# A change to a kernel

A Trainium2 kernel in raw Bass. Each change is traced through the code before it is run; then its result is given, and at the end why.

## The inputs

From the reference program:

~~~python
D_MODEL = 1024
BATCH = 1
SEQ = 512
DEPTH = 2
DEC_BATCH = 8
DEC_SEQ = 1
PAST_LEN = 4096
PAGE_SIZE = 128
N_A_LAYERS = DEPTH // 2
N_B_LAYERS = DEPTH - N_A_LAYERS
N_DENSE = (DEPTH + 1) // 2
N_MOE = DEPTH // 2
DN_HEADS = 6
DN_DK = 128
DN_DV = 128
DN_QK_DIM = DN_HEADS * DN_DK
DN_V_DIM = DN_HEADS * DN_DV
CONV_W = 4
CONV_DIM = 2 * DN_QK_DIM + DN_V_DIM
CHUNK = 64
MLA_HEADS = 6
Q_LORA = 384
KV_LORA = 256
QK_NOPE = 128
QK_ROPE = 64
V_HEAD = 128
ROPE_THETA = 10000.0
Q_BLOCK = 128
MLA_SCALE = (QK_NOPE + QK_ROPE) ** -0.5
N_MEM = 256
MEM_HEADS = 4
MEM_HD = 64
MEM_DIM = MEM_HEADS * MEM_HD
MIX_WIDTH = DN_V_DIM + MEM_DIM
IN_A = CONV_DIM + DN_V_DIM + 2 * DN_HEADS + MEM_DIM
IN_B = Q_LORA + MEM_DIM
D_FF = 2816
N_EXPERTS = 8
TOP_K = 2
D_FF_E = 1408
EPS = 1e-6
kernel_name = "yoco_gdn_mla_memory_decoder_step"
F32 = jnp.float32
~~~

The reference program's inputs, by name, type and shape:

~~~text
x_prompt: float32 [1, 512, 1024]
x_sample: float32 [8, 1, 1024]
cache_mem_k: float32 [2, 8, 256, 4, 64]
cache_mem_v: float32 [2, 8, 256, 4, 64]
cache_ckv: float32 [320, 128, 256]
cache_kpe: float32 [320, 128, 64]
state_delta: float32 [1, 8, 6, 128, 128]
state_conv: float32 [1, 8, 3, 2304]
page_table: int32 [8, 32]
mem_prompt: float32 [1, 256, 1024]
g_mix: float32 [2, 1024]
g_ffn: float32 [2, 1024]
g_final: float32 [1024]
w_in_a: float32 [1, 1024, 3340]
conv_w: float32 [1, 4, 2304]
a_log: float32 [1, 6]
dt_bias: float32 [1, 6]
g_onorm: float32 [1, 128]
w_in_b: float32 [1, 1024, 640]
g_qlora: float32 [1, 384]
w_q_b: float32 [1, 384, 1152]
g_kv: float32 [1024]
w_kv_a: float32 [1024, 320]
g_ckv: float32 [256]
w_uk: float32 [256, 6, 128]
w_uv: float32 [256, 6, 128]
g_mem: float32 [2, 1024]
w_mem_kv: float32 [2, 1024, 512]
w_out: float32 [2, 1024, 1024]
w_gate: float32 [1, 1024, 2816]
w_up: float32 [1, 1024, 2816]
w_down: float32 [1, 2816, 1024]
w_router: float32 [1, 1024, 8]
we_gate: float32 [1, 8, 1024, 1408]
we_up: float32 [1, 8, 1024, 1408]
we_down: float32 [1, 8, 1408, 1024]
~~~

## The kernel

This version passes the check below. Parts that the changes do not touch are left out, as marked.

~~~python
from contextlib import ExitStack
import concourse.bass as bass
from concourse import mybir
F32 = mybir.dt.float32
F32R = mybir.dt.float32r
U8 = mybir.dt.uint8
I32 = mybir.dt.int32
ALU = mybir.AluOpType
ACT = mybir.ActivationFunctionType
X = mybir.AxisListType.X
P = 128
D = 1024
KT = D // P
S = 512
NB = 8
T = S + NB
HALF = T // 2
HALVES = [(0, HALF), (HALF, T)]
NT = S // P
H = 6
HD = 128
CW = 4
QKV = 3 * H
CONV = QKV * HD
IN_A = CONV + H * HD + 2 * H + 256
MEM = 256
# ... lines 27 to 29 left out
KV = 256
ROPE = 64
QH = HD + ROPE
QHP = KV + ROPE
# ... lines 34 to 37 left out
PAGES = 32
GP = 8
NG = PAGES // GP
GROUPS = NB * NG
PSLOTS = 8
CHUNKS = GROUPS // 2
# ... lines 44 to 50 left out
GC = GP * QB
WS = 11
DS = 4
DENSE_WS = 8
GU_HIGH, D_HIGH = WS - DENSE_WS, 2
DENSE_USES = [len(range(s, 2 * FB, DENSE_WS)) for s in range(WS)]
# ... lines 57 to 65 stand in the diff
EX_LOADS = 2 * EX_PAIRS + 1
EX_AHEAD = 4
SS_AT = (NT + 1) * NE
# ... lines 69 to 77 left out
LENGTH_AT = [4, 6, 8, 10, 12, 14, 16] + [QKV + i for i in range(2 * H - 7)]
# ... lines 79 to 86 left out
YPARTS = [(0, 6 * P), (6 * P, D)]
# ... lines 88 to 90 left out
def build(nc, a, o):
    (y_prompt, y_sample, p_delta, p_conv, p_ckv, p_kpe, p_mem_k, p_mem_v, s_delta, s_conv, s_ckv, s_kpe) = o
    with ExitStack() as ctx:
# ... lines 94 to 100 left out
        def rounded(name, shape, over, at=0):
            return nc.alloc_sbuf_tensor_at(name, [P] + list(shape), F32R, offset=base[over] + at)[:]
# ... lines 103 to 106 left out
        hT = fixed("hT", [P, KT, T])
# ... lines 108 to 173 left out
        assert taken[0] <= shared, taken
# ... lines 175 to 181 left out
        assert taken[0] <= 600
        BGT = rstd[0:2 * H, :]
        arena_bytes = 102960
        arena = fixed("arena", [P, arena_bytes // 4])
        def place(at, *shape):
            n = 1
            for s in shape:
                n *= s
            assert at % 4 == 0 and at + 4 * n <= arena_bytes, (at, shape)
            v = arena[:, at // 4:at // 4 + n]
            if len(shape) == 2:
                v = v.rearrange("p (a b) -> p a b", a=shape[0])
            if len(shape) == 3:
                v = v.rearrange("p (a b c) -> p a b c", a=shape[0], b=shape[1])
            return v, at + 4 * n
        xtok, q = place(0, 5, D)
        gtok, q = place(q, D)
        cvtok, q = place(q, CONV)
        mtok, q = place(q, 2, D)
# ... lines 201 to 207 stand in the diff
        gdn0 = q
        U, q = place(q, 2, UW + 1)
        Y, q = place(q, 2, CONVW)
# ... lines 211 to 218 left out
        cout, _ = place(q, 2, 512)
        EG, q = place(q, S)
        DT, q = place(q, S)
        t1, _ = place(q, S)
# ... lines 223 to 233 stand in the diff
        d_ring, q = place(D_RING, DS, FB * P)
        def placed(name, q, *shape):
            _, end = place(q, *shape)
            return rounded(name, shape, "arena", q), end
        actH, q = placed("actH", 0, FB, T)
        actL, q = placed("actL", q, FB, T)
        hH, q = placed("hH", q, KT, T)
        hL = rounded("hL", [KT, T], "hT")
        d_high, q = placed("d_high", q, D_HIGH, FB * P)
        sg, q = place(q, 2, T)
        down_sum, q = place(q, 2, HALF)
        assert q <= D_RING
        square0, _ = place(0, KT, T)
        stream0, _ = place(FB * T * 4, KT, T)
        square1, _ = place(2 * FB * T * 4, KT, T)
        gu_high = rounded("gu_high", [GU_HIGH, KT, P], "w_ring", DENSE_WS * KT * P * 4)
        w_low = rounded("w_low", [WS, KT, P], "w_ring")
        d_low = rounded("d_low", [DS, FB * P], "arena", D_RING)
        xtok2, q = place(0, 5, D)
        gfin, q = place(q, D)
        back, _ = place(q, 10, D)
        htok, _ = place(q, 5, D)
        eact, q = placed("eact", q, FB, 2, SLOTS)
        eh, q = placed("eh", q, KT, 2, SLOTS)
# ... lines 258 to 260 left out
        yrow, q = place(q, 2, D)
        hrow, q = place(q, 2, D)
# ... lines 263 to 266 left out
        gu_at = [("arena", q + i * pair) for i in range(EX_SLOTS - 1)] + [("memkT", 0)]
        gu_slots = [both(f"gu_pair{i}", [KT, 2 * P], over, at) for i, (over, at) in enumerate(gu_at)]
        down_slots = [both(f"down_pair{i}", [FB, 2 * P], "w_ring", i * FB * 2 * P * 4) for i in range(EX_DOWN)]
        assert q % 32 == 0 and q + (EX_SLOTS - 1) * pair <= arena_bytes and EX_DOWN * FB * 2 == WS * KT
        ex_high = [rounded(f"ex_high{i}", [FB * P], "xT", i * FB * P * 4) for i in range(EX_HIGH)]
# ... lines 272 to 275 left out
        assert EX_HIGH * FB * P + (EX_OUT + 3) * SLOTS <= 2 * KT * T and base["hT"] == base["xT"] + KT * T * 4
        mq1, q = place(0, 2, T)
        after_mq1 = q
# ... lines 279 to 283 left out
        assert q - after_mq1 >= 4 * (TSLOTS - 1) * GP * QHP
# ... lines 285 to 288 left out
        mla0 = q
# ... lines 290 to 293 left out
        sq1, q = place(q, 3, T)
        rot, q = place(q, T)
# ... lines 296 to 302 stand in the diff
        Pa, q = place(q, NT, S)
        PTa, q = place(q, NT, S)
        page_slots, after_pages = place(mla0, PSLOTS - NG, GP * QHP)
        q = after_pages
        turned_last, after_pages = place(q, GP * QHP)
# ... lines 308 to 315 stand in the diff
        ring_slots = w_ring.rearrange("p s k c -> p (s k c)")[:, 0:NG * GP * QHP].rearrange("p (s c) -> p s c", s=NG)
        EARLY = NG // 2
        keys1 = w_ring.rearrange("p s k c -> p (s k c)")[:, EARLY * GP * QHP:EARLY * GP * QHP + NB * 2 * MEM].rearrange("p (n t c) -> p n t c", n=NB, t=2)
        assert EARLY * GP * QHP + NB * 2 * MEM <= NG * GP * QHP
        Wq = w_ring.rearrange("p s k c -> p (s k c)")[:, NG * GP * QHP:NG * GP * QHP + 2 * (CB + RB) * QB].rearrange("p (s c) -> p s c", s=2)
        assert NG * GP * QHP + 2 * (CB + RB) * QB <= WS * KT * P
# ... lines 322 to 325 left out
        def mem_space(at):
            Pm, q = place(at, 2, NT, MEM)
            PTm, q = place(q, 2, 2, S)
            prod, q = place(q, 2, MEM)
            Vb, q = place(q, NB, 2, MEM)
# ... lines 331 to 334 left out
        probs = [[qkv[:, 14 + 2 * i + t // 2, t % 2 * MEM:(t % 2 + 1) * MEM] for t in range(NT)] for i in range(2)]
        Pm1, PTm1, prod1, Vb1 = mem_space(mla0)
# ... lines 337 to 342 left out
        w_loaded = [sem(f"w_loaded{i}") for i in range(WS)]
        w_used = [sem(f"w_used{i}") for i in range(WS)]
# ... lines 345 to 361 left out
        h_ready = sem("h_ready")
# ... lines 363 to 377 left out
        samp_ready = sem("samp_ready")
# ... lines 379 to 423 left out
        h_high = sem("h_high")
        h_split = sem("h_split")
# ... lines 426 to 442 left out
        groups_used = sem("groups_used")
# ... lines 444 to 465 left out
        w_turn = [0]
        w_order = []
        loops = {}
        split_at = []
        loops["split_skip"] = 0
        top_user = {}
# ... lines 472 to 487 left out
        def filled(eng, key):
            b, _, s, v = result[key]
            eng.wait_ge(s, v)
            return bank[b]
        def bank_of(key):
            return bank[result[key][0]]
        def freed(eng, key):
            b, n, _, _ = result[key]
            eng.wait_ge(bank_free[b], n + 1)
        def weights_block(pe, key, rhs, spans, before=None):
            s = w_turn[0] % WS
            w_turn[0] += 1
            n = w_uses[s]
            w_uses[s] += 1
            w_order.append((key, s, n))
            pe.wait_ge(w_loaded[s], 16 * (n + 1))
            out = [claim(pe, (key, i), (w_used[s], n + 1)) for i in range(len(spans))]
            for kt in range(KT):
                if before is not None:
                    before(kt)
                for i, (lo, hi) in enumerate(spans):
                    mm = pe.matmul(out[i][:, 0:hi - lo], w_ring[:, s, kt, :], rhs[:, kt, lo:hi],
                                   start=(kt == 0), stop=(kt == KT - 1))
            mm.then_inc(w_used[s], 1)
        def split_parts(n):
            s, _, t, _ = split_at[n]
# ... lines 514 to 519 left out
        def block_used(eng, e, m, back=0):
            f0, w0, d0 = loops["dense"]
            if m < 2 * FB:
                s = m % DENSE_WS
                eng.wait_ge(w_used[s], e * DENSE_USES[s] + w0[s] + m // DENSE_WS + 1 - back * DENSE_USES[s])
# ... lines 525 to 545 left out
        def expert_loaded(eng, p, m):
            w0, d0, _ = loops["ex_loads"]
            if m < 2 * FB:
                j, _ = gu_load(m)
# ... lines 550 to 556 left out
        def expert_done(eng, p, m, back=0):
            eng.wait_ge(high_free, p * BLOCKS + (EX_HIGH + m + 1 - back * BLOCKS))
        block = ctx.enter_context(nc.Block())
        @block.tensor
        def _(pe):
# ... lines 562 to 569 left out
            def split_block(key, s, t, x_high, x_low, ready=None, late_ready=None):
                n, u = len(split_at), w_uses[s]
                w_uses[s] += 1
                w_order.append((key, s, u))
                split_at.append((s, u, t, top_user.get(t)))
                top_user[t] = s, u
                low, top = w_low[:, s], w_low[:, t]
                pe.wait_ge(split, n + 1 + loops["split_skip"])
                outs = [claim(pe, (key, i), (w_used[s], u + 1))[:, 0:HALF] for i in range(2)]
                for kt in range(KT):
                    if ready is not None:
                        ready(kt)
                    highs = [x_high[:, kt, lo:hi] for lo, hi in HALVES]
                    lows = [x_low[:, kt, lo:hi] for lo, hi in HALVES]
                    if late_ready is None:
                        mm = product(outs, low[:, kt, :], top[:, kt, :], lows, highs, kt == 0, kt == KT - 1)
                    else:
                        for out, x in zip(outs, highs):
                            pe.matmul(out, top[:, kt, :], x, start=(kt == 0), stop=False)
                        for out, x in zip(outs, highs):
                            pe.matmul(out, low[:, kt, :], x, start=False, stop=False)
                if late_ready is not None:
                    for kt in range(KT):
                        late_ready(kt)
                        for out, (lo, hi) in zip(outs, HALVES):
                            mm = pe.matmul(out, top[:, kt, :], x_low[:, kt, lo:hi], start=False, stop=(kt == KT - 1))
                mm.then_inc(w_used[s], 1)
# ... lines 597 to 663 left out
            for l in range(2):
                pe.wait_ge(mnT_ready, KT * (l + 1))
                for blk in range(4):
                    weights_block(pe, ("kv", l, blk), mnT[:, l], [(0, MEM)])
# ... lines 668 to 688 left out
                    mm = pe.matmul(b[0:n, t * n_cols:(t + 1) * n_cols], rstd[:, t * P:t * P + n], lane_of[:, 0:n_cols],
                                   start=True, stop=True)
                mm.then_inc(full(key), 1)
# ... lines 692 to 698 stand in the diff
                    i = LENGTH_AT.index(blk)
                    pe.wait_ge(l2_sq, i + 1)
                    for hf, (lo, hi) in enumerate(HALVES):
# ... lines 702 to 723 left out
            pe.wait_ge(cnew_ready, QKV)
            for g in range(5):
                n = min(4, QKV - 4 * g)
                b = claim(pe, ("cn", g))
                for j in range(n):
# ... lines 729 to 737 stand in the diff
            b = claim(pe, "skt")
            for h in range(H):
                mm = pe.matmul(b[rows_at(h), h // 4 * P:(h // 4 + 1) * P], qkv[:, H + h, T - QB:T], ident, start=True, stop=True)
# ... lines 741 to 744 left out
            def sample_reads(h):
                s = loops["state_slots"][h]
                b = claim(pe, "sk", pinned=7) if h == 0 else bank[7]
                pe.wait_ge(decayed, h + 1)
                for n in range(NB):
# ... lines 750 to 752 left out
                    if n == NB - 2:
                        mm.then_inc(w_used[s], 1)
# ... lines 755 to 886 left out
            def mem_out_rows(l, j):
# ... lines 888 to 895 left out
                mm.then_inc(full(("mo", l, j)), 1)
# ... lines 897 to 961 left out
            def dense_mixer(name, parts):
# ... lines 963 to 967 left out
                for e in range(parts):
                    for k in range(2 * FB):
                        s = k % DENSE_WS
                        _, low, top = block_parts(k)
                        pe.wait_ge(split, SPLIT_DENSE + e * BLOCKS + k + 1)
# ... lines 973 to 975 left out
                        for kt in range(KT):
                            if e == 0 and k == 0:
                                pe.wait_ge(h_split, PARTS_DENSE + kt + 1)
# ... lines 979 to 985 left out
                        mm.then_inc(w_used[s], 1)
                    pe.wait_ge(act_split, e * 2 * FB + 2 * FB + 1)
                    for i in range(KT):
                        _, low, top = block_parts(2 * FB + i)
                        pe.wait_ge(split, SPLIT_DENSE + e * BLOCKS + 2 * FB + i + 1)
# ... lines 991 to 1036 left out
            def mixed(kt):
                if kt < H:
                    pe.wait_ge(on_done, kt + 1)
                else:
                    freed(pe, ("mo", 0, 1))
                    pe.wait_ge(samp_ready, 1)
# ... lines 1043 to 1054 left out
            def kv_stream(kt):
                pe.wait_ge(h_ready, 2 * KT + kt + 1)
# ... lines 1057 to 1066 left out
            for blk in range(5):
                weights_block(pe, ("b", blk), stream1, HALVES, (lambda kt: pe.wait_ge(h_ready, 3 * KT + kt + 1)) if blk == 0 else None)
# ... lines 1069 to 1127 left out
            for h in range(H):
# ... lines 1129 to 1141 left out
                mm.then_inc(full(("ao", h)), 1)
# ... lines 1143 to 1196 left out
            for c in range(CHUNKS + 2):
# ... lines 1198 to 1204 left out
                for blk in range(CB + RB):
                    if c < CHUNKS:
# ... lines 1207 to 1211 left out
                    if 1 <= c <= CHUNKS and blk == 1:
                        largest_in_row(c - 1)
                    if 1 <= c <= CHUNKS and blk == 4:
# ... lines 1215 to 1217 left out
                if 1 <= c <= CHUNKS:
                    v = c - 1
                    pv = claim(pe, ("pv", v), (groups_used, 2 * v + 2), pinned=6 + v % 2)
                    for i in range(2 * GP):
                        values, _ = page_slot(2 * v + i // GP)
                        t, g = i % GP, i % 4
                        if t == 0:
                            pe.wait_ge(pexpT_ready, 2 * v + i // GP + 1)
                        mm = pe.matmul(pv[g * QB:(g + 1) * QB, 0:KV], pexpT[:, v % 2, i * QB:(i + 1) * QB],
                                       values[:, t * KV:(t + 1) * KV], start=(i < 4), stop=(i >= 2 * GP - 4))
                        if t == GP - 1:
                            mm.then_inc(groups_used, 1)
            lanes[0] = 8
            pe.wait_ge(olat_ready, NB)
            b = claim(pe, "ov")
            for h in range(H):
                for ct in range(2):
# ... lines 1235 to 1241 stand in the diff
            turn[0] = 0
            for hf in range(2):
                claim(pe, (("part", NORM_FFN1), hf), pinned=4 + hf)
# ... lines 1245 to 1247 left out
            def lane_parts(kt0):
                square_pair(NORM_FFN1, square2, kt0, 3 * KT + 5)
# ... lines 1250 to 1257 stand in the diff
            lanes[0] = 8
            turn[0] = 0
# ... lines 1260 to 1311 left out
            with pe.Fori(0, PASSES) as p:
                with pe.If(p < n_passes):
                    for m in range(2 * FB):
# ... lines 1315 to 1317 left out
                        _, low, top = expert_parts(m)
                        pe.wait_ge(split, p * BLOCKS + split0 + m + 1)
# ... lines 1320 to 1335 left out
                    for i in range(KT):
                        bk = 4 + i % 2
                        j, half = divmod(i, 2)
                        _, low, top = expert_parts(2 * FB + i)
                        pe.wait_ge(split, p * BLOCKS + split0 + 2 * FB + i + 1)
# ... lines 1341 to 1350 left out
        def _(dve):
# ... lines 1352 to 1356 left out
            def weights_low(n, skip=0):
                raw_block, low, top = split_parts(n)
                dve.wait_ge(high, skip + n + 1)
                dve.tensor_tensor(low, raw_block, top.bitcast(F32), ALU.subtract).then_inc(split, 1)
            def stream_low(low, src, top, nth):
                dve.wait_ge(h_high, nth + 1)
                dve.tensor_tensor(low, src, top.bitcast(F32), ALU.subtract).then_inc(h_split, 1)
            def norm(i, g, nth, new=True):
# ... lines 1365 to 1367 left out
                for kt in range(KT):
                    dve.scalar_tensor_tensor(out=hT[:, kt, :], in0=xT[:, kt, :], scalar=gains[:, kt, GAIN[g]:GAIN[g] + 1],
                                             in1=rstd, op0=ALU.mult, op1=ALU.mult).then_inc(h_ready, 1)
# ... lines 1371 to 1377 left out
            for l in range(2):
                for kt in range(KT):
                    b = filled(dve, ("memT", kt // 2))
                    dve.tensor_scalar(mnT[:, l, kt, :], b[:, (kt % 2) * MEM:(kt % 2 + 1) * MEM],
# ... lines 1382 to 1386 left out
            dve.tensor_copy(convw.rearrange("p a b -> p (a b)"), b[:, 0:QKV * 28]).then_inc(free("convw"), 1)
            for kt in range(KT):
                b = filled(dve, ("xT", kt))
                dve.tensor_copy(xT[:, kt, 0:S], b).then_inc(free(("xT", kt)), 1)
            b = filled(dve, "xTs")
# ... lines 1392 to 1398 stand in the diff
            link(dve.tensor_scalar(page_f, page_f, float(P // GP), run, ALU.mult, ALU.add))
            dve.tensor_copy(page_rows, page_f).then_inc(page_rows_ready, 1)
# ... lines 1401 to 1434 left out
            for blk in range(QKV):
# ... lines 1436 to 1441 left out
                for j in range(CW):
                    tap = convw[:, blk, 24 + j:25 + j]
                    if j == 0:
                        dve.tensor_scalar(y, u[:, 0:CONVW], tap, None, ALU.mult).then_inc(conv_y, 1)
                    else:
# ... lines 1447 to 1452 stand in the diff
                    gate_values()
                if blk == 4:
# ... lines 1455 to 1457 left out
                if blk - 2 in LENGTH_AT:
                    unit_length(LENGTH_AT.index(blk - 2))
# ... lines 1460 to 1465 stand in the diff
            dve.tensor_reduce(mask8, ident.rearrange("p (g k) -> p k g", k=QB)[:, QB - NB:QB, :], X, ALU.add)
            dve.tensor_tensor(qkp, qkv[:, 0:H, S:T], qkv[:, H:2 * H, S:T], ALU.mult).then_inc(qk_prod, 1)
# ... lines 1468 to 1480 left out
            for grp in range(2):
# ... lines 1482 to 1530 left out
                for c in range(NT):
                    cc = slice(c * P, (c + 1) * P)
                    for i, h in enumerate(heads):
                        b = filled(dve, ("o", h, c))
                        dve.tensor_copy(hT[:, h, cc], b[:, 0:P]).then_inc(free(("o", h, c)), 1)
# ... lines 1536 to 1547 left out
                if grp == 0:
# ... lines 1549 to 1554 left out
                    dve.tensor_tensor(hT[:, 0:H, S:T], sa, read[:, :, :, 0], ALU.add).then_inc(free("sk"), 1)
# ... lines 1556 to 1572 left out
            def mem_keys(l, n):
                _, _, Kb, prod, _ = mem_bufs[l]
# ... lines 1575 to 1591 left out
            def mem_sample_out(l):
# ... lines 1593 to 1601 left out
                dve.engine_nop().then_inc(samp_ready, 1)
# ... lines 1603 to 1622 left out
            def head_norm(h):
                for hf, (lo, hi) in enumerate(HALVES):
                    key = ("onr", h, hf)
                    b = filled(dve, key)
                    dve.tensor_tensor(hT[:, h, lo:hi], hT[:, h, lo:hi], b[:, 0:HALF], ALU.mult).then_inc(free(key), 1)
# ... lines 1628 to 1630 left out
            def to_stream(dst, kt, g):
                dve.tensor_scalar(dst[:, kt, :], xT[:, kt, :], gains[:, kt, GAIN[g]:GAIN[g] + 1], None, ALU.mult).then_inc(h_ready, 1)
            def low_stream(kt):
                dve.wait_ge(h_high, PARTS_DENSE + kt + 1)
                dve.tensor_tensor(hL[:, kt, :], stream0[:, kt, :], hH[:, kt, :].bitcast(F32), ALU.subtract).then_inc(h_split, 1)
# ... lines 1636 to 1639 left out
            def low_part(n):
                raw_block, low, top = block_parts(n % BLOCKS)
                dve.wait_ge(high, SPLIT_DENSE + n + 1)
# ... lines 1643 to 1819 left out
            def turn_rope(G):
# ... lines 1821 to 1823 left out
                _, kpe = page_slot(G)
                dve.transpose(turned[G % TSLOTS][:, GP * KV:GP * QHP], kpe)
            def turn_part(G, part):
                at = slice(part * GP * KV // 2, (part + 1) * GP * KV // 2)
                ckv, _ = page_slot(G)
# ... lines 1829 to 1835 left out
            for c in range(CHUNKS + 2):
# ... lines 1837 to 1867 left out
                if 1 <= c <= CHUNKS:
# ... lines 1869 to 1874 left out
                if 2 * c + 2 < GROUPS:
                    turn_part(2 * c + 2, 1)
                if 1 <= c <= CHUNKS:
# ... lines 1878 to 1881 left out
                if 2 * c + 3 < GROUPS:
# ... lines 1883 to 1885 left out
                if c >= 3 and c % 2:
# ... lines 1887 to 1896 left out
                    freed(dve, ("pvT", done))
                    for ct in range(2):
# ... lines 1899 to 1915 stand in the diff
                freed(dve, (("o", 1, blk), 1))
                to_stream(stream2, blk, NORM_FFN1)
            def over(v):
                return v.unsqueeze(2).to_broadcast([P, 5, NE])
            dve.memset(rtok, 1.0).then_inc(h_ready, 1)
# ... lines 1921 to 1923 left out
            dve.reciprocal(rtok, rtok).then_inc(h_ready, 1)
            dve.wait_ge(h_ready, 5 * KT + 2)
# ... lines 1926 to 1976 left out
            f0, _, _ = loops["experts"]
            split0 = SPLIT_EX
            per = EXPERT_USES
            for g in range(4):
                dve.wait_ge(h_high, PARTS_EX + g + 1)
# ... lines 1982 to 1993 left out
            with dve.Fori(0, PASSES) as p:
                with dve.If(p < n_passes):
                    def low_part(m):
                        raw_block, low, top = expert_parts(m)
                        dve.wait_ge(high, p * BLOCKS + split0 + m + 1)
# ... lines 1999 to 2017 left out
                    for g in range(4):
                        dve.wait_ge(h_high, p * 4 + PARTS_EX + 4 + g + 1)
# ... lines 2020 to 2048 left out
        def _(act):
# ... lines 2050 to 2057 left out
            def weights_high(n):
                s, u, _, before = split_at[n]
                raw_block, _, top = split_parts(n)
                act.wait_ge(w_loaded[s], 16 * (u + 1))
                if before is not None:
                    act.wait_ge(w_used[before[0]], before[1] + 1)
                act.activation(top, raw_block, ACT.Copy).then_inc(high, 1)
            def stream_high(top, src):
                act.activation(top, src, ACT.Copy).then_inc(h_high, 1)
            def squares(ready):
                for kt in range(KT):
                    ready(kt)
                    act.activation(hT[:, kt, :], xT[:, kt, :], ACT.Square).then_inc(sq_done, 1)
# ... lines 2071 to 2078 left out
            def stream_rms(i):
                parts(("part", i))
                rms(i, QB * D)
# ... lines 2082 to 2086 left out
            act.activation(memss, memss, ACT.Sqrt, bias=epst[:, 0:1], scale=1.0 / D).then_inc(mem_sq, 1)
            freed(act, "xTs")
            squares(lambda kt: None)
            for l in range(2):
# ... lines 2091 to 2094 left out
                for t in range(2):
                    b = filled(act, ("mtok", l, t))
                    act.activation(mkt[:, l, t, :], b[:, 0:MEM], ACT.Copy)
# ... lines 2098 to 2104 stand in the diff
                y = Y[:, blk % 2, :]
                act.activation(qkv[:, blk, 0:S], y[:, 0:S], ACT.Silu).then_inc(qkv_ready, 1)
                act.activation(qkv[:, blk, S:T], y[:, S + 3::CW], ACT.Silu).then_inc(qkv_ready, 1)
            def l2_root(blk):
# ... lines 2109 to 2111 left out
                for hf, (lo, hi) in enumerate(HALVES):
                    b = filled(act, ("l2", blk, hf))
                    act.activation(nr0[:, blk % 2, lo:hi], b[:, 0:HALF], ACT.Sqrt, bias=epst[:, 1:2] if q else epst[:, 0:1],
# ... lines 2115 to 2120 stand in the diff
                        act.wait_ge(conv_y, CW * (blk - 1))
                        act.wait_ge(cnew_ready, blk - 1)
                    copy(keys[0], u[:, 3:3 + HALF])
# ... lines 2124 to 2126 left out
                elif blk < QKV + H:
                    for hf, (lo, hi) in enumerate(HALVES):
                        copy(keys[hf], zs[:, blk - QKV, lo:hi], func=ACT.Silu)
                else:
                    for hf, (lo, hi) in enumerate(HALVES):
                        copy(keys[hf], mq0[:, blk - QKV - H, lo:hi])
# ... lines 2133 to 2139 left out
                if 1 <= blk <= QKV:
                    silu(blk - 1)
                if blk - 1 in LENGTH_AT:
                    l2_root(LENGTH_AT.index(blk - 1))
                if blk + 1 in LENGTH_AT:
                    i = LENGTH_AT.index(blk + 1)
# ... lines 2146 to 2164 left out
            act.wait_ge(conv_y, CW * QKV)
            act.wait_ge(cnew_ready, QKV)
            act.wait_ge(qkv_ready, 2 * QKV)
            def decay(h):
                s = loops["state_slots"][h]
                act.wait_ge(w_loaded[s], 16 * (loops["ring_before"][s] + 1))
# ... lines 2171 to 2174 left out
            def mask_keys(part):
                s = loops["mask_slots"][part]
                act.wait_ge(w_used[s], loops["ring_before"][s])
# ... lines 2178 to 2240 left out
            def mem_queries(l):
                b = filled(act, ("mqs", l))
                act.activation(mqst[0:NB, :], b[0:NB, 0:MEM], ACT.Copy).then_inc(free(("mqs", l)), 1)
# ... lines 2244 to 2263 left out
            def high_part(n):
                f0, w0, d0 = loops["dense"]
                e, m = divmod(n, BLOCKS)
                raw_block, _, top = block_parts(m)
                if m < 2 * FB:
                    s = m % DENSE_WS
                    act.wait_ge(w_loaded[s], e * 16 * DENSE_USES[s] + 16 * (w0[s] + m // DENSE_WS + 1))
# ... lines 2271 to 2275 left out
                if n < GU_HIGH:
                    s = DENSE_WS + (n + 1) % GU_HIGH
                    act.wait_ge(w_used[s], w0[s])
# ... lines 2279 to 2296 left out
            def square_of(dst, kt, nth):
                act.wait_ge(h_ready, nth + kt + 1)
                act.activation(dst[:, kt, :], xT[:, kt, :], ACT.Square).then_inc(sq_done, 1)
            freed(act, ("ds", H - 1, NT - 1))
            for h in range(H):
                act.activation(sqb[:, h, :], hT[:, h, :], ACT.Square).then_inc(on_sq, 1)
# ... lines 2303 to 2320 left out
            for kt in range(KT):
# ... lines 2322 to 2324 left out
                act.wait_ge(h_ready, KT + kt + 1)
                act.activation(hH[:, kt, :], stream0[:, kt, :], ACT.Copy).then_inc(h_high, 1)
# ... lines 2327 to 2348 left out
            for h in range(H):
# ... lines 2350 to 2359 left out
                copy(("ao", h), hT[:, h, 0:S])
# ... lines 2361 to 2364 left out
            for c in range(CHUNKS):
# ... lines 2366 to 2381 left out
                for half in range(2):
                    for a in range(QUAD):
                        src = pturn[half * QB:(half + 1) * QB, c % 2, :].rearrange("k (t a h) -> k t a h", t=GP, a=QUAD)[:, :, a, :]
# ... lines 2385 to 2408 stand in the diff
            for hf, (lo, hi) in enumerate(HALVES):
                copy((("part", NORM_FFN1), hf), rstd2[:, lo:hi])
            parts("rt_part")
            act.wait_ge(h_ready, 5 * KT + 1)
            b = filled(act, "rt")
            act.activation(rtok[:, 0:NT], b[:, SS_AT:SS_AT + 2 * NT:2], ACT.Sqrt, bias=epst[:, 0:1], scale=1.0 / (QB * D))
            act.activation(rtok[0:NB, NT:NT + 1], b[0:NB, SS_AT + 2 * NT:SS_AT + 2 * NT + 1], ACT.Sqrt, bias=epst[0:NB, 0:1],
                           scale=1.0 / (QB * D)).then_inc(sq_done, 1)
# ... lines 2417 to 2419 left out
            act.wait_ge(h_ready, 5 * KT + 2)
# ... lines 2421 to 2427 left out
            for g in range(4):
                b = filled(act, ("hx", g))
                act.activation(ehH[:, 2 * g:2 * g + 2, :], b[:, 0:2 * SLOTS].rearrange("p (a b) -> p a b", a=2), ACT.Copy).then_inc(h_high, 1)
# ... lines 2431 to 2439 left out
            with act.Fori(0, PASSES) as p:
                with act.If(p < n_passes):
                    def high_part(m):
                        raw_block, _, top = expert_parts(m)
                        expert_loaded(act, p, m)
                        act.wait_ge(high_free, p * BLOCKS + m + 1)
# ... lines 2446 to 2461 left out
                    for g in range(4):
                        act.wait_ge(hx, p * 4 + 4 + g + 1)
                        act.activation(ehH[:, 2 * g:2 * g + 2, :], bank[6 + g % 2][:, 0:2 * SLOTS].rearrange("p (a b) -> p a b", a=2),
                                       ACT.Copy).then_inc(h_high, 1)
# ... lines 2466 to 2482 left out
        def _(pool):
# ... lines 2484 to 2497 left out
            for l in range(2):
                for t in range(2):
                    freed(pool, ("mtok", l, t))
                    pool.dma_start(mem_out_k[l, t], mkt[:, l, t, :]).then_inc(mem_out, 16)
# ... lines 2502 to 2521 left out
            for g in range(5):
                n = min(4, QKV - 4 * g) * P
                cols = slice(g * 512, g * 512 + n)
                freed(pool, ("cn", g))
                pool.dma_start(p_conv[0, 0, :, cols], cout[0:3, g % 2, 0:n]).then_inc(co_out[g % 2], 16)
                pool.dma_start(s_conv[0, :, CW - 2, cols], cout[3:11, g % 2, 0:n]).then_inc(co_out[g % 2], 16)
# ... lines 2528 to 2584 left out
            def query_weights(n):
                if n >= 2:
                    pool.wait_ge(sc_done, NG * (n - 1))
# ... lines 2588 to 2592 left out
            for s in range(WS):
                if loops["projected"][s]:
                    pool.wait_ge(w_used[s], loops["projected"][s])
# ... lines 2596 to 2607 left out
            for G in range(PSLOTS, GROUPS):
                if G % NG == 0:
                    query_weights(G // NG)
                pool.wait_ge(groups_used, G - PSLOTS + 1)
# ... lines 2612 to 2634 left out
            with pool.Fori(0, PASSES) as p:
                with pool.If(p < n_passes):
                    pool.wait_ge(hx, p * 4 + 4)
                    pool.dma_start(hrow[0:ROWS], pass_rows(p + 1)).then_inc(hrow_in, 16)
                    pool.wait_ge(high_free, p * BLOCKS + EX_HIGH)
# ... lines 2640 to 2668 left out
        def _(sp):
            def load(dst, src, signal):
                sp.dma_start(dst, src).then_inc(signal, 16)
# ... lines 2672 to 2687 left out
            def weights(keys):
                for key in keys:
                    at, s, n = w_order.pop(0)
                    assert at == key
                    if n:
                        sp.wait_ge(w_used[s], n)
# ... lines 2694 to 2698 left out
                    elif kind == "a":
                        at = blk * P if blk < QKV + H else IN_A - MEM + (blk - QKV - H) * P
# ... lines 2701 to 2705 left out
                    elif kind == "ckv":
                        w = rows(a["w_kv_a"])[:, :, KV:KV + ROPE]
                        sp.dma_start(dst[:, :, 0:ROPE], w).then_inc(tables_in, 16)
                        sp.wait_ge(tables_in, 16)
# ... lines 2710 to 2716 left out
            sp.dma_start(g_on, a["g_onorm"].rearrange("l p -> p l"),
                         allow_slow_non_contiguous=True).then_inc(small_in, 16)
            sp.dma_start(g_ql, a["g_qlora"][0].rearrange("(k p) -> p k", p=P),
                         allow_slow_non_contiguous=True).then_inc(small_in, 16)
            sp.dma_start(g_ck, a["g_ckv"].rearrange("(k p) -> p k", p=P),
# ... lines 2722 to 2725 left out
            for j in range(GP):
                sp.dma_start(page_rows[j * P // GP:(j + 1) * P // GP, :],
                             a["page_table"].rearrange("n (g j) -> j (n g)", j=GP)[j].partition_broadcast(P // GP),
                             allow_slow_non_contiguous=True).then_inc(table_in, 16)
            weights([("a", i) for i in range(QKV + H + 2)])
# ... lines 2731 to 2737 stand in the diff
                ck = a["cache_mem_k"][l].rearrange("n (t p) h d -> n p t (h d)", p=P)
                for n in range(NB):
                    if n >= 2:
                        sp.wait_ge(kb_in[n % 2], 16 * (NB // 2 * l + n // 2))
# ... lines 2742 to 2747 left out
            def dense_mixer(name, parts, wg, wu, wd):
                f0, w0, d0 = loops[name]
                with sp.Fori(0, parts) as e:
                    for k in range(2 * FB):
                        s = k % DENSE_WS
                        sp.wait_ge(w_used[s], e * DENSE_USES[s] + w0[s] + k // DENSE_WS)
                        load(w_ring[:, s, :, :], (wu if k % 2 else wg)(e, k // 2), w_loaded[s])
                    for i in range(KT):
                        s, r = i % DS, i // DS
                        sp.wait_ge(d_used[s], e * 2 + d0[s] + r)
                        load(d_ring[:, s, :].rearrange("p (f c) -> p f c", f=FB), wd(e, i), d_loaded[s])
            freed(sp, ("ds", H - 1, NT - 1))
            sp.wait_ge(pd_out, 16 * H)
            memory_keys(0)
            memory_values(0)
            filled(sp, ("outer", H - 1, 1))
            weights([("o", 0, i) for i in range(3, 5)])
            sp.wait_ge(sd_out, 16 * H)
            weights([("o", 0, i) for i in range(5, KT)])
            filled(sp, ("mos", 0))
# ... lines 2768 to 2772 left out
            sp.wait_ge(d_used[DS - 1], loops["dense"][2][DS - 1] + 2 * DENSE_PARTS)
# ... lines 2774 to 2781 left out
            for s in range(WS):
                if loops["projected"][s]:
                    sp.wait_ge(w_used[s], loops["projected"][s])
# ... lines 2785 to 2788 left out
            for i in range(KT):
                k = ((i + 1) * KT * P - 1) // (GP * QHP)
                sp.wait_ge(groups_used, max(G for G in range(GROUPS) if G % PSLOTS == k) + 1)
                weights([("o", 1, i)])
            filled(sp, "ov")
            sp.wait_ge(rows_out, 16 * ZFILL)
            sp.wait_ge(ck_out, 16 * 10)
            load(gfin, a["g_final"].partition_broadcast(P), tables_in)
            w0, d0, _ = loops["ex_loads"]
            sp.wait_ge(spread, 160)
            for s in range(WS):
                sp.wait_ge(w_used[s], w0[s])
            sp.wait_ge(routed, 4)
            n_passes = sp.value_load(table[0:1, PASSES:PASSES + 1], min_val=1, max_val=PASSES)
            with sp.Fori(0, PASSES) as p:
                with sp.If(p < n_passes):
# ... lines 2805 to 2807 left out
                    for j in range(EX_LOADS):
                        s, r = j % EX_SLOTS, j // EX_SLOTS
                        sp.wait_ge(w_used[s], p * EX_USES[s] + w0[s] + r)
                        dst, _ = gu_slots[s]
# ... lines 2812 to 2817 left out
                    for s in range(EX_DOWN):
                        sp.wait_ge(d_used[s], p + d0[s])
                        load(down_slots[s][0], columns("we_down", s * 2 * P, (s + 1) * 2 * P), d_loaded[s])
            for t in range(NT + 1):
                sp.wait_ge(normed, t + 1)
# ... lines 2823 to 2826 left out
            sp.wait_ge(y_done, 16 * 5)
# ... lines 2828 to 2879 left out
~~~

## The check

Each version is built for the chip and then run in the instruction-level simulator with its race detector on. The run must end, and the outputs must be finite and agree with the reference within bounds. A version can fail by a data race, a semaphore race, a deadlock, NaN or inf, wrong values, a read of memory that it has not written, or a refusal by the build. The simulator fills memory that was never written with NaN and refuses most reads of bytes that still belong to an earlier tile.

## Change 1, to the kernel above

~~~diff
--- before.py
+++ after.py
@@ -57,9 +57,9 @@
 DENSE_USES[DENSE_WS:] = [0] * GU_HIGH
 BLOCKS = 2 * FB + KT
 SPLIT_AHEAD = 2
-SPLIT_DENSE, PARTS_DENSE = 0, 0
-SPLIT_O1, PARTS_O1 = 60, 8
-SPLIT_EX, PARTS_EX = 68, 17
+SPLIT_A, PARTS_A = 0, 0
+SPLIT_DENSE, PARTS_DENSE = 26, 8
+SPLIT_EX, PARTS_EX = 86, 16
 EXPERT_USES = [6, 5, 6, 5, 4, 4, 6, 6]
 EX_SLOTS, EX_DOWN, EX_HIGH, EX_OUT = 5, 4, 5, 4
 EX_PAIRS = FB // 2
@@ -201,7 +201,7 @@
         mnT, q = place(q, 2, KT, MEM)
         mscr, q = place(q, D)
         kvT, q = place(q, 2, 4, MEM)
-        mkt, q = place(q, 2, 2, MEM)
+        mkt, mkt_end = place(q, 2, 2, MEM)
         qkv, q = place(0, QKV, T)
         zs, q = place(q, H, T)
         mq0, q = place(q, 2, T)
@@ -223,11 +223,14 @@
         kbg, q = place(q, S)
         vn, q = place(q, 3, P)
         St, q = place(q, 3, P)
+        lmask_at = q
         lmw, q = place(q, 2 * LEVELS * P // 4)
         lmask = lmw.bitcast(U8).rearrange("p (l j) -> p l j", l=2 * LEVELS)
         sqb, q = place(gdn0, H, T)
         nrow, q = place(q, T)
         Vb0, _ = place(q, NB, 2, MEM)
+        assert mkt_end + KT * T * 4 <= lmask_at
+        hH0 = rounded("hH0", [KT, T], "arena", mkt_end)
         ktok = hT[:, KT - 1, 0:2 * P].rearrange("p (a c) -> p a c", a=2)
         vtok2 = Pm32.rearrange("p (a c) -> p a c", a=2)
         D_RING = arena_bytes // 32 * 32 - DS * FB * P * 4
@@ -296,7 +299,7 @@
         qlr, q = place(q, 3, T)
         rstd2, _ = place(q, T)
         stream1, _ = place(10400, KT, T)
-        square2, _ = place(mla0 + KT * T * 4, KT, T)
+        square2, _ = place(0, KT, T)
         stream2, _ = place(mla0, KT, T)
         knT, q = place(mla0, H, S)
         vtok, q = place(q, NT, H * P)
@@ -308,8 +311,6 @@
         turned3, _ = place(after_mq1, TSLOTS - 1, GP * QHP)
         turned = [turned3[:, k, :] for k in range(TSLOTS - 1)] + [turned_last]
         fourfold, _ = place(0, 4, 4 * QB)
-        oH1, q1 = placed("oH1", 5 * D * 4 - KT * T * 4, KT, T)
-        assert q1 <= after_mq1 + 2 * GP * QHP * 4
         wkT, q = place(q, H, 2 * P)
         wq8, q = place(after_pages, (CB + RB) * NB * H)
         zrow, q = place(q, ZCOLS)
@@ -692,7 +693,10 @@
             pe.wait_ge(lanes_ready, 2)
             lane_sums("ba_part", wba_lanes, hT, lambda kt: pe.wait_ge(h_ready, kt + 1))
             for blk in range(QKV + H + 2):
-                weights_block(pe, ("a", blk), hT, HALVES)
+                if blk == 0:
+                    split_block(("a", blk), 0, DENSE_WS, hH0, hL, lambda kt: pe.wait_ge(h_high, kt + 1), lambda kt: pe.wait_ge(h_split, kt + 1))
+                else:
+                    split_block(("a", blk), blk % DENSE_WS, DENSE_WS + blk % GU_HIGH, hH0, hL)
                 if blk == 0:
                     token_rows("ba", "ba_part", SEL)
                 if blk in LENGTH_AT:
@@ -729,9 +733,9 @@
                     mm = pe.transpose(b[0:11, j * P:(j + 1) * P], cnew[:, 4 * g + j, :], ident)
                 mm.then_inc(full(("cn", g)), 1)
             pe.wait_ge(l2_done, 2 * H)
-            t0 = w_turn[0]
-            loops["mask_slots"] = [(t0 + 3 + i) % WS for i in range(2)]
-            loops["state_slots"] = [(t0 + 5 + h) % WS for h in range(H)]
+            w_turn[0] = 1
+            loops["mask_slots"] = [4, 5]
+            loops["state_slots"] = [6, 7, 8, 9, 10, 0]
             loops["ring_before"] = list(w_uses)
             for s in loops["state_slots"]:
                 w_uses[s] += 1
@@ -1235,7 +1239,10 @@
                     mm = pe.matmul(b[:, h * NB:(h + 1) * NB], wuv[:, ct, h * P:(h + 1) * P], olat[:, ct, h * NB:(h + 1) * NB],
                                    start=(ct == 0), stop=(ct == 1))
             mm.then_inc(full("ov"), 1)
-            top_user.clear()
+            freed(pe, "ov")
+            freed(pe, ("ao", H - 1))
+            freed(pe, ("mo", 1, 1))
+            pe.wait_ge(samp_ready, 2)
             while w_turn[0] % WS:
                 w_turn[0] += 1
             lanes[0] = 4
@@ -1250,8 +1257,7 @@
                 pe.wait_ge(h_ready, 4 * KT + kt0 + 2)
                 lane_pair("rt_part", wrt_lanes, stream2, kt0)
             for blk in range(KT):
-                split_block(("o", 1, blk), blk, DENSE_WS + blk % 2, oH1, hL,
-                            (lambda kt: pe.wait_ge(h_split, PARTS_O1 + (KT + 1))) if blk == 0 else None)
+                weights_block(pe, ("o", 1, blk), hT, HALVES)
                 if blk in (3, 5, 7):
                     lane_parts(blk - 3)
             lane_parts(KT - 2)
@@ -1392,7 +1398,14 @@
             dve.tensor_copy(xT[:, :, S:T], b[:, 0:KT * NB].rearrange("p (k n) -> p k n", k=KT)).then_inc(free("xTs"), 1)
             freed(dve, "xTs")
             freed(dve, "convw")
+            weights_low(0)
+            weights_low(1)
             norm(NORM_MIX0, NORM_MIX0, 1)
+            for hf in range(2):
+                filled(dve, ("ba_part", hf))
+            for kt in range(KT):
+                stream_low(hL[:, kt, :], hT[:, kt, :], hH0[:, kt, :], kt)
+            weights_low(2)
             dve.wait_ge(table_in, 16 * GP)
             dve.tensor_copy(page_f, page_rows).then_inc(page_rows_ready, 1)
             dve.wait_ge(page_rows_ready, 1)
@@ -1447,6 +1460,7 @@
                         dve.wait_ge(conv_y, CW * blk + j)
                         dve.scalar_tensor_tensor(out=y, in0=u[:, j:j + CONVW], scalar=tap, in1=y, op0=ALU.mult,
                                                  op1=ALU.add).then_inc(conv_y, 1)
+                weights_low(blk + GU_HIGH)
                 if blk == 0:
                     gate_inputs()
                 if blk == 1:
@@ -1460,6 +1474,8 @@
             for blk in range(2 * H):
                 if LENGTH_AT[blk] + 2 >= QKV:
                     unit_length(blk)
+                    if LENGTH_AT[blk] + GU_HIGH + 3 < QKV + H + 2:
+                        weights_low(LENGTH_AT[blk] + GU_HIGH + 3)
             dve.wait_ge(l2_done, 2 * H)
             dve.wait_ge(act_split, 1)
             dve.tensor_scalar(later, incl, -1.0, -NEG, ALU.add, ALU.mult)
@@ -1899,17 +1915,9 @@
                         ins = dve.tensor_tensor(olat[:, ct, done:H * NB:NB], otmp[:, ct, :], tot, ALU.mult)
                     ins.then_inc(olat_ready, 1)
                     dve.wait_ge(olat_ready, done + 1)
-                if c == CHUNKS - 1:
-                    for kt in range(KT):
-                        cols = slice(0, S if kt < H else T)
-                        stream_low(hL[:, kt, cols], hT[:, kt, cols], oH1[:, kt, cols], PARTS_O1 + kt)
             b = filled(dve, "ov")
             dve.tensor_copy(hT[:, 0:H, S:T], b[:, 0:H * NB].rearrange("p (h n) -> p h n", h=H)).then_inc(free("ov"), 1)
-            weights_low(0, 2 * BLOCKS)
-            stream_low(hL[:, 0:H, S:T], hT[:, 0:H, S:T], oH1[:, 0:H, S:T], PARTS_O1 + KT)
             for blk in range(KT):
-                if blk + 1 < KT:
-                    weights_low(0 + blk + 1, 2 * BLOCKS)
                 for hf in range(2):
                     add_to_stream((("o", 1, blk), hf), blk, hf)
                 freed(dve, (("o", 1, blk), 0))
@@ -2098,7 +2106,12 @@
                     act.activation(memv[:, l, t, :], b[:, MEM:2 * MEM], ACT.Copy).then_inc(free(("mtok", l, t)), 1)
                 if l == 0:
                     rms(NORM_MIX0, QB * D)
-            act.wait_ge(h_ready, KT)
+                    weights_high(0)
+                    weights_high(1)
+            for kt in range(KT):
+                act.wait_ge(h_ready, kt + 1)
+                stream_high(hH0[:, kt, :], hT[:, kt, :])
+            weights_high(2)
             parts("ba_part")
             def silu(blk):
                 act.wait_ge(conv_y, CW * (blk + 1))
@@ -2115,6 +2128,8 @@
                                    scale=float(HD) if q else 1.0).then_inc(free(("l2", blk, hf)), 1)
             for blk in range(QKV + H + 2):
                 keys = [(("a", blk), hf) for hf in range(2)]
+                if blk + GU_HIGH < QKV + H + 2:
+                    weights_high(blk + GU_HIGH)
                 if blk < QKV:
                     u = U[:, blk % 2, :]
                     if blk >= 2:
@@ -2385,24 +2400,12 @@
                         dst = pexpT[a * QB:(a + 1) * QB, c % 2, half * GC:(half + 1) * GC].rearrange("k (t j) -> k t j", t=GP)[:, :, 0:HS]
                         ins = act.activation(dst, src, ACT.Copy)
                     ins.then_inc(pexpT_ready, 1)
-                if c == CHUNKS - 2:
-                    for kt in range(KT):
-                        if kt == H:
-                            act.wait_ge(samp_ready, 2)
-                        stream_high(oH1[:, kt, 0:S] if kt < H else oH1[:, kt, :], hT[:, kt, 0:S] if kt < H else hT[:, kt, :])
                 if c % 2:
                     act.wait_ge(pexp_ready, n + 1)
                     if n >= 2:
                         filled(act, ("pvT", n - 2))
                     copy(("pv", c - 1), pvs2[n % 2], scale=corr[:, n % 2:n % 2 + 1])
-            act.wait_ge(groups_used, GROUPS - NG)
-            weights_high(0)
-            weights_high(0 + 1)
-            freed(act, "ov")
-            stream_high(oH1[:, 0:H, S:T], hT[:, 0:H, S:T])
             for kt in range(KT):
-                if kt + 2 < KT:
-                    weights_high(0 + kt + 2)
                 freed(act, (("o", 1, kt), 0))
                 freed(act, (("o", 1, kt), 1))
                 act.activation(square2[:, kt, :], xT[:, kt, :], ACT.Square).then_inc(sq_done, 1)
@@ -2731,7 +2734,10 @@
             weights([("o", 0, i) for i in range(3)])
             for h in range(H):
                 s = loops["state_slots"][h]
-                sp.wait_ge(w_used[s], loops["ring_before"][s])
+                if s < DENSE_WS:
+                    sp.wait_ge(w_used[s], loops["ring_before"][s])
+                else:
+                    filled(sp, (("a", QKV + H + 1), 1))
                 load(state_of(h).rearrange("p (n v) -> p n v", n=NB), a["state_delta"][0, :, h].rearrange("n k v -> k n v"), w_loaded[s])
             def memory_keys(l):
                 Kb = mem_bufs[l][2]
~~~

### Trace

1. The hunks, in order.
 - Constants: SPLIT_A/PARTS_A = 0, SPLIT_DENSE/PARTS_DENSE = 26/8, SPLIT_EX/PARTS_EX = 86/16. The O1 pair is gone.
 - `mkt_end` is named, and `hH0` [KT, T] F32R sits in the arena at `mkt_end`, with an assert against `lmask_at`.
 - `square2` moves to arena byte 0; `oH1` is removed.
 - PE: the 26 "a" blocks become `split_block`, raw slot `blk % 8`, top slot `8 + blk % 3`.
 - PE: `w_turn[0] = 1`, with fixed mask and state slots.
 - PE: before layer 1's output blocks come `freed` on "ov", "ao", "mo" and `samp_ready` 2. Those blocks go back to `weights_block` on hT.
 - DVE: `weights_low(0)`, `(1)`, the norm, waits on "ba_part", eight `stream_low`, `weights_low(2)`.
 - DVE: one `weights_low(blk + GU_HIGH)` per conv block, then a few in the tail loop. The O1 low parts are removed.
 - ACT: `weights_high(0..2)`, eight `stream_high`, `weights_high(blk + GU_HIGH)` in the block loop. The O1 high parts are removed.
 - SP: state loads into slots 8 and up wait on the last "a" block.

2. Constants. QKV + H + 2 = 18 + 6 + 2 = 26 split blocks. The old SPLIT_O1 = 60 equals `2 * BLOCKS`, so BLOCKS = 30 and 26 + 60 = 86. Stream parts: 8 for "a" and 8 for dense give 16. These sums are right provided that the "a" phase issues 26 increments on both `high` and `split`.

3. `hH0` placement. The printed sizes give xtok 20480, gtok to 24576, cvtok to 33792, mtok to 41984, mnT to 58368, mscr to 62464, kvT to 70656 and mkt to 74752. `hH0` is 8*520*4 = 16640 bytes and would end at 91392. It lies behind mkt, so the memory K DMA is not overwritten. qkv, zs and mq0 end at 54080, below it. Which conv-phase buffers sit between is decided by omitted lines; the assert covers only the end against lmask.

4. Is hT overwritten while still read? hL shares hT's bytes. DVE waits on `filled(dve, ("ba_part", hf))` for both halves, so PE's lane sums have finished reading. `stream_low` waits on `h_high` kt+1, so ACT has read that column block. Elementwise in place is sound. The late `h_split` wait in block 0 protects PE's reads of the low part.

5. Slots. The kv blocks take turns 0 to 7, so slots 0 to 7 have one use each. Old t0 was 8 + 26 = 34, and 34 % 11 = 1, so `w_turn[0] = 1` keeps the rotation. Old mask slots were 37 % 11 = 4 and 5, old state slots 6, 7, 8, 9, 10, 0; the fixed lists agree. Slots 8 to 10 are never raw slots in this phase, so `ring_before` = 0 there and `decay` waits for `w_loaded` 16, the first load. Their last readers are blocks 23, 24 and 25. SP waits on ("a", 25), and the Trainium skill's TensorE page says matmuls complete in program order. That closes.

6. ACT's high parts. Before the loop come 0, 1, 2; inside, blk+3 while below 26, so blk 0 gives 3, blk 10 gives 13, blk 22 gives 25. That is 26 calls, each once and in order. `weights_high(3)` waits for block 0, the earlier user of top slot 8. Block 0 needs high(0), low(0) and the stream parts, all issued already.

7. DVE's low parts. Before the loop: 0, 1, 2. GU_HIGH = 11 - 8 = 3. The loop `for blk in range(QKV)` with `weights_low(blk + GU_HIGH)` gives 3 at blk 0, 12 at blk 9 and 20 at blk 17. `split` then stands at 21. Blocks 21 to 25 remain, five of them.

8. Does the tail loop supply those five? LENGTH_AT = [4, 6, 8, 10, 12, 14, 16, 18, 19, 20, 21, 22]. The outer condition `LENGTH_AT[blk] + 2 >= QKV` admits 16, 18, 19, 20, 21, 22. The inner one, `LENGTH_AT[blk] + GU_HIGH + 3 < 26`, adds 6:
 - 16: `weights_low(22)`
 - 18: `weights_low(24)`
 - 19: `weights_low(25)`
 - 20, 21, 22: 26 and above, nothing.
Calls 21 and 23 are missing. The total is 3 + 18 + 3 = 24 increments of `split`, not 26. No other added DVE line calls it with those numbers, and unchanged code could not be subtracting "a" blocks that were not split before.

9. Following PE from there. Block n waits `pe.wait_ge(split, n + 1)`, skip being 0.
 - Block 21 waits for 22. That value comes from low(22), which waited for `high` 23 (ACT issues high(22) at its blk 19, after block 19 is used). PE then reads slot 5 still holding raw weights, so the product is roughly doubled: finite but wrong. The read is ordered behind the DMA through `w_loaded`, `high` and `split`, so it is not a race.
 - Block 22 waits for 23, supplied by low(24). high(24) needs block 21 used, which holds.
 - Block 23 waits for 24, supplied by low(25), and again reads raw data in slot 7.
 - Block 24 waits for 25. DVE has issued 24.

10. Can anything else raise `split`? Only later DVE code does, first the dense `low_part`. DVE must first pass the delta-rule section and most of layer 0's output blocks, for example `filled(dve, ("o", h, c))`, which PE produces after its blocks 24 and 25. PE is in order and stands at block 24. ACT's copy of ("a", 24) waits for that bank, and SP's loads into slots 8 to 10 wait for ("a", 25). The cycle is closed on every schedule.

11. Remaining places. `square2` at byte 0 spans 16640 bytes, over mq1 and what follows; PE now waits for "ao", "mo" and `samp_ready` 2, but ACT's first Square waits only for ("o", 1, 0), which PE issues after those waits, so it is covered for those readers. The removed `oH1` has no remaining printed user. Layer 1's output blocks take slots 0 to 7 from a `w_turn` rounded to 11, matching the slots used before.

12. Weighing. Two low parts are never computed. The wrong products of blocks 21 and 23 come first in time, but no output can be compared because PE then waits at block 24 for `split` 25 with only 24 increments ever reachable. The overlap of `hH0` with conv-phase buffers rests on unprinted lines and remains only a possibility. The forecast is a hang.

Verdict before the run: it deadlocks (chance of passing: 4 in 100).

### Result

The version read memory that it had not written, or went out of bounds.

~~~text
RuntimeError: Attempt to read data for sbuf tensor w_low_56 (id: 39) accessed memory that's potentially conflicting with
  - w_ring (line 95, 
~~~

## Trying a fix

Steps 8 and 9 found this fault: low parts 21 and 23 are never made. The refused read of `w_low_56` over `w_ring` fits block 21's read of raw slot 5, before step 9's hang at block 24. The message is cut after line 95, `w_ring`'s line.

~~~diff
--- before.py
+++ after.py
@@ -1472,9 +1472,10 @@
                 if blk - 2 in LENGTH_AT:
                     unit_length(LENGTH_AT.index(blk - 2))
+            weights_low(QKV + GU_HIGH)
             for blk in range(2 * H):
                 if LENGTH_AT[blk] + 2 >= QKV:
                     unit_length(blk)
-                    if LENGTH_AT[blk] + GU_HIGH + 3 < QKV + H + 2:
-                        weights_low(LENGTH_AT[blk] + GU_HIGH + 3)
+                    if blk + QKV - 2 < QKV + H + 2:
+                        weights_low(blk + QKV - 2)
             dve.wait_ge(l2_done, 2 * H)
             dve.wait_ge(act_split, 1)
~~~

Low part 21 now comes before the tail loop, and its indices 6 to 9 supply 22 to 25, so `split` reaches 26 in block order. Each part needs only ACT's start of block n - 3, which earlier low parts and unit lengths allow. Those waits rest partly on left-out lines. The fault may also have hidden an overlap of `hH0` with a buffer written while the last blocks run, but the placement sums look roomy, so a pass is likely. Chance of passing: 77 in 100.

The patched version passed the check.

The run confirms that supplying low parts 21 to 25 in block order ends the refused read and that the kernel then finishes; the patched version was not run on a chip. The patch cures the fault and gives up nothing of the change. The forecast's "needs only ACT's start of block n - 3" is false: `weights_high(n)` also waits for `w_loaded[s]` and for block n - 3's use. "Look roomy" guessed at left-out buffers.

## Why change 1 failed

The rule comes from the check's description and the message: most reads of bytes that still belong to another tensor are refused. Before the change `weights_block` read these weights through `w_ring`, the name under which the DMA wrote them, after `w_loaded`, so no low part was needed.

By the code a chip would be harmed too (not run): raw weights used as the low part, then a wait in block 24 for 25 against 24 increments.

The trace in hindsight. Steps 7 to 9 found the missing calls and the bad read. Step 9 then misjudged it: "PE then reads slot 5 still holding raw weights, so the product is roughly doubled: finite but wrong." That assumed the simulator would let the read through because the DMA was ordered before it. Ordering clears only the race. The check also "refuses most reads of bytes that still belong to an earlier tile". The printed `w_low = rounded("w_low", [WS, KT, P], "w_ring")` makes a second tensor over the ring. Asking who last wrote slot 5 under `w_low` for block 21 would have given the answer: the load had since written it under `w_ring`, and no low part followed.

Step 12 made the ranking error. It said the wrong products "come first in time" yet chose the wait at block 24, three blocks later. The counts in steps 8 and 10 hold by the code. That hang is a second effect of the same two missing calls, hidden behind the refused read, and no run showed it. The patched version does not have it, since it makes all 26 calls.

To carry over. When parts made for several blocks are counted by one semaphore, list the block indices that the producer really handles, not only the total, because a later index can satisfy an earlier block's wait. Where the low part is a second tensor over the raw ring, rank the unwritten read at the first skipped block ahead of any hang the short count causes later.
